# Tidying of the mixer's slot schedule helpers (GLA steps per slot, tile lookup, normalisation slot) and of the vector engine's modulation helper

A Trainium2 kernel in raw Bass, reviewed for correctness before it was run.

## The reference

~~~python
import jax, jax.numpy as jnp
from jax import lax
import numpy as np
D_MODEL = 1024
BATCH = 1
SEQ = 512
DEPTH = 1
DEC_BATCH = 1
DEC_SEQ = 64
PAST_LEN = 256
CHUNK = 64
GLA_HEADS = 4
GLA_DK = 64
GLA_DV = 128
GLA_LOWRANK = 16
GLA_TAU = 16.0
GLA_BLOCK = 16
ATT_HEADS = 8
ATT_KV_HEADS = 2
ATT_HD = 64
IDX_HEADS = 4
IDX_DIM = 64
TOPK_MAX = 256
D_FF = 2816
EPS = 1e-6
GLA_QK = GLA_HEADS * GLA_DK
GLA_V = GLA_HEADS * GLA_DV
ATT_Q = ATT_HEADS * ATT_HD
ATT_KV = ATT_KV_HEADS * ATT_HD
MIX_WIDTH = GLA_V + ATT_Q
IN_WIDTH = 2 * GLA_QK + GLA_V + GLA_LOWRANK + GLA_V + ATT_Q + 2 * ATT_KV + IDX_HEADS * IDX_DIM + IDX_DIM + IDX_HEADS
kernel_name = 'hybrid_gla_dsa_macaron_stream_step'
def _split_points():
    sizes = (GLA_QK, GLA_QK, GLA_V, GLA_LOWRANK, GLA_V, ATT_Q, ATT_KV, ATT_KV, IDX_HEADS * IDX_DIM, IDX_DIM, IDX_HEADS)
    pts, acc = [], 0
    for s in sizes[:-1]:
        acc += s
        pts.append(acc)
    return pts
def _alibi_slopes():
    return jnp.asarray([2.0 ** (-8.0 * (h + 1) / ATT_HEADS) for h in range(ATT_HEADS)], jnp.float32)
def _rmsnorm(x, g):
    xf = x.astype(jnp.float32)
    y = xf * lax.rsqrt(jnp.mean(xf * xf, axis=-1, keepdims=True) + EPS)
    return (y * g.astype(jnp.float32)).astype(x.dtype)
def _swiglu(h, w_gate, w_up, w_down):
    return (jax.nn.silu(h @ w_gate) * (h @ w_up)) @ w_down
def _gla_recurrence(q, k, v, log_a, s0):
    B, L, H, _ = q.shape
    DV = v.shape[-1]
    C = GLA_BLOCK
    pad = (-L) % C
    f32 = jnp.float32
    padw = ((0, 0), (0, pad), (0, 0), (0, 0))
    q, k, v, log_a = (jnp.pad(t.astype(f32), padw) for t in (q, k, v, log_a))
    n = (L + pad) // C
    def to_blocks(t):
        return t.reshape(B, n, C, H, t.shape[-1]).transpose(1, 0, 3, 2, 4)
    qb, kb, vb, gb = (to_blocks(t) for t in (q, k, v, log_a))
    bb = jnp.cumsum(gb, axis=3)
    causal = jnp.tril(jnp.ones((C, C), dtype=bool))
    def step(S, blk):
        qc, kc, vc, bc = blk
        tot = bc[:, :, -1:, :]
        q_dec = qc * jnp.exp(bc)
        k_dec = kc * jnp.exp(-bc)
        k_end = kc * jnp.exp(tot - bc)
        A = jnp.where(causal, jnp.einsum('bhtk,bhsk->bhts', q_dec, k_dec), 0.0)
        o = jnp.einsum('bhtk,bhkv->bhtv', q_dec, S) + jnp.einsum('bhts,bhsv->bhtv', A, vc)
        S = S * jnp.exp(tot)[:, :, 0, :, None] + jnp.einsum('bhsk,bhsv->bhkv', k_end, vc)
        return S, o
    sT, ob = lax.scan(step, s0.astype(f32), (qb, kb, vb, bb))
    o = ob.transpose(1, 0, 3, 2, 4).reshape(B, n * C, H, DV)[:, :L]
    return o, sT
def _gla_mixer(gq, gk, gv, ga, gr, w_a2, b_a, g_gla, s0):
    B, L, _ = gq.shape
    q = gq.reshape(B, L, GLA_HEADS, GLA_DK) * (GLA_DK ** -0.5)
    k = gk.reshape(B, L, GLA_HEADS, GLA_DK)
    v = gv.reshape(B, L, GLA_HEADS, GLA_DV)
    log_a = jax.nn.log_sigmoid((ga @ w_a2 + b_a).astype(jnp.float32)) / GLA_TAU
    log_a = log_a.reshape(B, L, GLA_HEADS, GLA_DK)
    o, sT = _gla_recurrence(q, k, v, log_a, s0)
    o = _rmsnorm(o.astype(gv.dtype), g_gla).reshape(B, L, GLA_V)
    return o * jax.nn.silu(gr), sT.astype(s0.dtype)
def _dsa_block(q, iq, iw, q_pos, k_all, v_all, ik_all, topk):
    B, Q = q.shape[:2]
    Lk = k_all.shape[1]
    f32 = jnp.float32
    k_pos = jnp.arange(Lk, dtype=jnp.int32)
    limit = (q_pos // CHUNK + 1) * CHUNK
    logits = jnp.einsum('bqhd,bld->bqhl', iq.astype(f32), ik_all)
    score = jnp.einsum('bqh,bqhl->bql', iw.astype(f32), jax.nn.relu(logits))
    admissible = k_pos[None, :] < limit[:, None]
    score = jnp.where(admissible[None], score, -jnp.inf)
    _, idx = lax.top_k(score, topk)
    sel_pos = k_pos[idx]
    sel_ok = sel_pos < limit[None, :, None]
    gather = jax.vmap(lambda rows, i: rows[i])
    kg = gather(k_all, idx).astype(f32)
    vg = gather(v_all, idx).astype(f32)
    qg = q.astype(f32).reshape(B, Q, ATT_KV_HEADS, ATT_HEADS // ATT_KV_HEADS, ATT_HD)
    s = jnp.einsum('bqgrd,bqkgd->bqgrk', qg, kg) * (ATT_HD ** -0.5)
    dist = jnp.abs(q_pos[None, :, None] - sel_pos).astype(f32)
    slopes = _alibi_slopes().reshape(ATT_KV_HEADS, ATT_HEADS // ATT_KV_HEADS)
    s = s - slopes[None, None, :, :, None] * dist[:, :, None, None, :]
    s = jnp.where(sel_ok[:, :, None, None, :], s, -jnp.inf)
    p = jax.nn.softmax(s, axis=-1)
    o = jnp.einsum('bqgrk,bqkgd->bqgrd', p, vg)
    return o.reshape(B, Q, ATT_Q).astype(q.dtype)
def _layer(x, c, past_k, past_v, past_ik, s0,
           w_ada, b_ada, g_ffn1, w1_gate, w1_up, w1_down, g_mix, w_in, w_a2, b_a, g_gla,
           g_q, g_k, w_out, g_ffn2, w2_gate, w2_up, w2_down, g_out):
    B, L, _ = x.shape
    P = past_k.shape[1]
    mod = jax.nn.silu(c) @ w_ada + b_ada
    sh1, sc1, gt1, sh2, sc2, gt2, sh3, sc3, gt3 = jnp.split(mod[:, None, :], 9, axis=-1)
    h = _rmsnorm(x, g_ffn1) * (1 + sc1) + sh1
    x = x + 0.5 * gt1 * _swiglu(h, w1_gate, w1_up, w1_down)
    h = _rmsnorm(x, g_mix) * (1 + sc2) + sh2
    z = h @ w_in
    gq, gk, gv, ga, gr, aq, ak, av, iq, ik, iw = jnp.split(z, _split_points(), axis=-1)
    gla_out, sT = _gla_mixer(gq, gk, gv, ga, gr, w_a2, b_a, g_gla, s0)
    q = _rmsnorm(aq.reshape(B, L, ATT_HEADS, ATT_HD), g_q)
    k = _rmsnorm(ak.reshape(B, L, ATT_KV_HEADS, ATT_HD), g_k)
    v = av.reshape(B, L, ATT_KV_HEADS, ATT_HD)
    iq = iq.reshape(B, L, IDX_HEADS, IDX_DIM)
    iw = iw * ((IDX_HEADS * IDX_DIM) ** -0.5)
    k_all = jnp.concatenate([past_k.astype(k.dtype), k], axis=1)
    v_all = jnp.concatenate([past_v.astype(v.dtype), v], axis=1)
    ik_all = jnp.concatenate([past_ik.astype(ik.dtype), ik], axis=1).astype(jnp.float32)
    q_pos = P + jnp.arange(L, dtype=jnp.int32)
    topk = min(TOPK_MAX, (P + L) // 4)
    if L <= CHUNK:
        att = _dsa_block(q, iq, iw, q_pos, k_all, v_all, ik_all, topk)
    else:
        n = L // CHUNK
        def to_chunks(t):
            return t.reshape(B, n, CHUNK, *t.shape[2:]).swapaxes(0, 1)
        att = lax.map(lambda a: _dsa_block(a[0], a[1], a[2], a[3], k_all, v_all, ik_all, topk),
                      (to_chunks(q), to_chunks(iq), to_chunks(iw), q_pos.reshape(n, CHUNK)))
        att = att.swapaxes(0, 1).reshape(B, L, ATT_Q)
    x = x + gt2 * (jnp.concatenate([gla_out, att], axis=-1) @ w_out)
    h = _rmsnorm(x, g_ffn2) * (1 + sc3) + sh3
    x = x + 0.5 * gt3 * _swiglu(h, w2_gate, w2_up, w2_down)
    x = _rmsnorm(x, g_out)
    return x, k, v, ik, sT
def setup_inputs(seed: int = 0) -> dict:
    key = jax.random.key(seed)
    ks = iter(jax.random.split(key, 40))
    f32 = jnp.float32
    def nrm(shape, scale):
        return jax.random.normal(next(ks), shape, f32) * scale
    def gain(shape):
        return 1.0 + 0.02 * jax.random.normal(next(ks), shape, f32)
    D = D_MODEL
    return {
        'x_prompt': nrm((BATCH, SEQ, D), 1.0),
        'x_sample': nrm((DEC_BATCH, DEC_SEQ, D), 1.0),
        'c_prompt': nrm((BATCH, D), 1.0),
        'c_sample': nrm((DEC_BATCH, D), 1.0),
        'cache_k': nrm((DEPTH, DEC_BATCH, PAST_LEN, ATT_KV_HEADS, ATT_HD), 1.0),
        'cache_v': nrm((DEPTH, DEC_BATCH, PAST_LEN, ATT_KV_HEADS, ATT_HD), 1.0),
        'cache_idx_k': nrm((DEPTH, DEC_BATCH, PAST_LEN, IDX_DIM), 1.0),
        'state_gla': nrm((DEPTH, DEC_BATCH, GLA_HEADS, GLA_DK, GLA_DV), 0.5),
        'w_ada': nrm((DEPTH, D, 9 * D), 0.5 * D ** -0.5),
        'b_ada': nrm((DEPTH, 9 * D), 0.02),
        'g_ffn1': gain((DEPTH, D)),
        'w1_gate': nrm((DEPTH, D, D_FF), D ** -0.5),
        'w1_up': nrm((DEPTH, D, D_FF), D ** -0.5),
        'w1_down': nrm((DEPTH, D_FF, D), D_FF ** -0.5),
        'g_mix': gain((DEPTH, D)),
        'w_in': nrm((DEPTH, D, IN_WIDTH), D ** -0.5),
        'w_a2': nrm((DEPTH, GLA_LOWRANK, GLA_QK), GLA_LOWRANK ** -0.5),
        'b_a': nrm((DEPTH, GLA_QK), 0.1),
        'g_gla': gain((DEPTH, GLA_DV)),
        'g_q': gain((DEPTH, ATT_HD)),
        'g_k': gain((DEPTH, ATT_HD)),
        'w_out': nrm((DEPTH, MIX_WIDTH, D), MIX_WIDTH ** -0.5),
        'g_ffn2': gain((DEPTH, D)),
        'w2_gate': nrm((DEPTH, D, D_FF), D ** -0.5),
        'w2_up': nrm((DEPTH, D, D_FF), D ** -0.5),
        'w2_down': nrm((DEPTH, D_FF, D), D_FF ** -0.5),
        'g_out': gain((DEPTH, D)),
    }
def reference(x_prompt, x_sample, c_prompt, c_sample, cache_k, cache_v, cache_idx_k, state_gla,
              w_ada, b_ada, g_ffn1, w1_gate, w1_up, w1_down, g_mix, w_in, w_a2, b_a, g_gla,
              g_q, g_k, w_out, g_ffn2, w2_gate, w2_up, w2_down, g_out):
    yp, ys = x_prompt, x_sample
    Bp = x_prompt.shape[0]
    pk_l, pv_l, pik_l, ps_l = [], [], [], []
    sk_l, sv_l, sik_l, ss_l = [], [], [], []
    empty_k = jnp.zeros((Bp, 0, ATT_KV_HEADS, ATT_HD), x_prompt.dtype)
    empty_ik = jnp.zeros((Bp, 0, IDX_DIM), x_prompt.dtype)
    zero_s = jnp.zeros((Bp, GLA_HEADS, GLA_DK, GLA_DV), state_gla.dtype)
    for l in range(DEPTH):
        params = (w_ada[l], b_ada[l], g_ffn1[l], w1_gate[l], w1_up[l], w1_down[l], g_mix[l], w_in[l],
                  w_a2[l], b_a[l], g_gla[l], g_q[l], g_k[l], w_out[l], g_ffn2[l], w2_gate[l], w2_up[l],
                  w2_down[l], g_out[l])
        yp, k1, v1, i1, s1 = _layer(yp, c_prompt, empty_k, empty_k, empty_ik, zero_s, *params)
        ys, k2, v2, i2, s2 = _layer(ys, c_sample, cache_k[l], cache_v[l], cache_idx_k[l], state_gla[l], *params)
        pk_l.append(k1); pv_l.append(v1); pik_l.append(i1); ps_l.append(s1)
        sk_l.append(k2); sv_l.append(v2); sik_l.append(i2); ss_l.append(s2)
    return (yp, ys,
            jnp.stack(pk_l), jnp.stack(pv_l), jnp.stack(pik_l), jnp.stack(ps_l),
            jnp.stack(sk_l), jnp.stack(sv_l), jnp.stack(sik_l), jnp.stack(ss_l))
_drawn_inputs = setup_inputs
def setup_inputs(seed=0):
    import zlib
    import numpy as np
    out = dict(_drawn_inputs(seed))
    spreads = {}
    factors = {'cache_k': 23.844,
     'state_gla': 3.783,
     'g_ffn1': 8.0,
     'g_gla': 179.603,
     'g_q': 200.0,
     'g_k': 25.048,
     'g_ffn2': 22.531,
     'g_out': 21.742,
     'cache_v': 8.0,
     'cache_idx_k': 6.005}
    for name, (base, spread) in spreads.items():
        noise = np.random.default_rng([zlib.crc32(name.encode()), seed]).standard_normal(out[name].shape)
        drawn = base * np.exp(spread * noise) if base else spread * noise
        out[name] = __import__('jax').numpy.asarray(drawn.astype(out[name].dtype))
    for name, factor in factors.items():
        out[name] = (out[name] * factor).astype(out[name].dtype)
    return out
~~~

## The kernel before

This version passed the check below.

Parts that the change does not touch are left out, as marked.

~~~python
from contextlib import ExitStack
import numpy as np
import concourse.bass as bass
from concourse import mybir
ALU = mybir.AluOpType
ACT = mybir.ActivationFunctionType
F32 = mybir.dt.float32
F32R = mybir.dt.float32r
I32 = mybir.dt.int32
P = 128
D = 1024
KD = D // P
DFF = 2816
NF = DFF // P
NPROMPT = 512
NSAMPLE = 64
T = NPROMPT + NSAMPLE
HALF = T // 2
PAST = 256
LSAMPLE = PAST + NSAMPLE
CREDIT = 2
LAG = 5
SPARE = 2
GLA_HEADS, GLA_DK, GLA_DV, LOWRANK, GBLOCK = 4, 64, 128, 16, 16
TAU = 16.0
HEADS, KV_HEADS, HD = 8, 2, 64
PER_KV = HEADS // KV_HEADS
IDX_HEADS = 4
EPS = 1e-6
TOPK_PROMPT = min(256, NPROMPT // 4)
TOPK_SAMPLE = min(256, LSAMPLE // 4)
INADMISSIBLE = -3.0e38
TAKEN = -3.4e38
DROPPED = -1.0e30
IQ, IK, GA, AK, AV, AQ, GQ, GK, GV, GR = 0, 2, 3, 4, 5, 6, 10, 12, 14, 18
NZ = 22
BESIDE = (9 * KD - 2 * KD) // 2
MIXER_LOADS = 16 * 7
DOWN_PARTS = ((0, 6), (6, 5), (11, 6), (17, 5))
TILES = [(P * i, P, P * (i + 1), TOPK_PROMPT // 8) for i in range(4)] + [(NPROMPT, NSAMPLE, LSAMPLE, TOPK_SAMPLE // 8)]
SAMPLE = 4
CONST_AT = {}
# ... lines 43 to 45 left out
NCONST = sum(w for _, w in CONST_AT.values())
def program(nc, I, O):
    with ExitStack() as ctx:
        at = [-(-nc.sbuf_base // 64) * 64]
        def place(name, shape, dt=F32, offset=None):
            size = 4 * int(np.prod(shape[1:]))
            if offset is None:
# ... lines 53 to 126 left out
        def c(name, rows=P):
            a, w = CONST_AT[name]
            return const[0:rows, a:a + w]
        ident = c("ident")
        qk_sum = c("qk_sum").rearrange("p (j r) -> p j r", j=5)
# ... lines 132 to 136 left out
        acc = ctx.enter_context(nc.psum_tensor("acc", [P, 4, 512], F32))
        aux = ctx.enter_context(nc.psum_tensor("aux", [P, 4, 512], F32))
        def sem(name):
            return ctx.enter_context(nc.semaphore(name))
        def accumulator(b):
            return acc[:, 2 * b:2 * b + 2, 0:HALF]
        def wide(b):
            return aux[:, 2 * b:2 * b + 2, 0:HALF]
        unused_products = aux[:, 2:4, :]
        scaled_x = tmp_a[:, 0, :], tmp_a[:, 1, :], sumsq[:, :]
        def halves(ap):
            return ap.rearrange("p (a n) -> p a n", a=2)
        small_in, x_in, mixer_in = sem("small_in"), sem("x_in"), sem("mixer_in")
        units_in = [sem(f"units_in{n}") for n in range(KD // 2)]
# ... lines 151 to 155 left out
        cond_ready, cond_all_ready, start_sum, ada_step, ada_kept = (
            sem(n) for n in ("cond_ready", "cond_all_ready", "start_sum", "ada_step", "ada_kept"))
        mod_ready, shift_ready = sem("mod_ready"), sem("shift_ready")
        consts_ready, sq_ready, sumsq_ready, ss_ready, rms_ready, rstd_ready, scaled_first, scaled, shifted, h_ready = (
            sem(n) for n in ("consts_ready", "sq_ready", "sumsq_ready", "ss_ready", "rms_ready", "rstd_ready",
                             "scaled_first", "scaled", "shifted", "h_ready"))
        silu_ready, g_full, g_rounded, g_ready, x_part, x_added, square_made = (
            sem(n) for n in ("silu_ready", "g_full", "g_rounded", "g_ready", "x_part", "x_added", "square_made"))
        z_ready, mix_rounded, mix_ready = sem("z_ready"), sem("mix_rounded"), sem("mix_ready")
        iw_made, iw_ready, logit_made, relu_ready, logit_used = (
            sem(n) for n in ("iw_made", "iw_ready", "logit_made", "relu_ready", "logit_used"))
        top_found, top_taken, tick = sem("top_found"), sem("top_taken"), sem("tick")
        za_made, log_ready, decay_ready, exp_ready, gla_in_ready = (
            sem(n) for n in ("za_made", "log_ready", "decay_ready", "exp_ready", "gla_in_ready"))
        qk_sq, qk_ss, qk_rms, qk_rstd, qk_wide, qk_ready = (
            sem(n) for n in ("qk_sq", "qk_ss", "qk_rms", "qk_rstd", "qk_wide", "qk_ready"))
        v_turned, v_ready = sem("v_turned"), sem("v_ready")
        tok_made, tok_ready, block_ready, attn_made, attn_ready, u_made, s_ready, inter_made, o_ready, s_first = (
            sem(n) for n in ("tok_made", "tok_ready", "block_ready", "attn_made", "attn_ready", "u_made",
                             "s_ready", "inter_made", "o_ready", "s_first"))
        o_within, attn_zero, q_zero, q_apart = sem("o_within"), sem("attn_zero"), sem("q_zero"), sem("q_apart")
        gla_sq, gla_ss, gla_ss_kept, gla_rms, gla_rstd, gla_wide = (
            sem(n) for n in ("gla_sq", "gla_ss", "gla_ss_kept", "gla_rms", "gla_rstd", "gla_wide"))
        s_made, s_biased, p_exp, p_ready, pT_made, pT_ready, pv_made, att_ready = (
            sem(n) for n in ("s_made", "s_biased", "p_exp", "p_ready", "pT_made", "pT_ready", "pv_made",
                             "att_ready"))
        y_ready, y_gained, y_pool_ready = sem("y_ready"), sem("y_gained"), sem("y_pool_ready")
        Y_POOL, Y_VECTOR = (1, 3, 6), (0, 2, 4, 5, 7)
        stored, y_stored = sem("stored"), sem("y_stored")
        act_step, vec_step = sem("act_step"), sem("vec_step")
        FFN1, DOWN1, Z0, WOUT, FFN2, DOWN2 = np.cumsum([0, 2 * NF, 4 * KD, NZ, KD, 2 * NF]).tolist()
        SLOTS = len(TILES) * HEADS
        STEPS = T // GBLOCK
        NORM_SLOT = 36
        def gla_steps(m):
            return [2 * m, 2 * m + 1] if m < 4 else [m + 4] if m + 4 < STEPS + 4 else []
        def tile_of(m):
            return (0, 1, 2, 3, 4)[m // HEADS]
        def state_slot(n):
            return (n + n // (NPROMPT // GBLOCK)) % 9
        def first_free(n):
            return n - 7 + n // (NPROMPT // GBLOCK)
        block = ctx.enter_context(nc.Block())
        @block.sync
        def _(sp):
            def load(u, slot, source, nk=KD):
                sp.wait_ge(split, u + 1)
                sp.dma_start(raw[:, slot, 0:nk, :], source.rearrange("p (k n) -> p k n", k=nk)).then_inc(raw_in[slot], 16)
            def load_pair(p):
                for j in range(2):
                    sp.wait_ge(ada_step, p * 4 + (2 * j - 2 + SPARE))
                    sp.dma_start(ada[:, j, :], I["w_ada_rows"][p * 2 + (KD + j)]).then_inc(ada_in[j], 16)
            def load_ffn(n, first, down_first):
                w_gate, w_up, w_down = I[f"w{n}_gate"], I[f"w{n}_up"], I[f"w{n}_down"]
                with sp.Fori(0, NF) as f:
                    load(f * 2 + first, 0, w_gate[f])
                    load(f * 2 + (first + 1), 1, w_up[f])
                    if n == 1:
                        load_pair(f)
                with sp.Fori(0, KD // 2) as i:
                    for j in range(2):
                        for q, (k0, nk) in enumerate(DOWN_PARTS):
                            load(i * 8 + (down_first + 4 * j + q), q % 2, w_down[i * 2 + j][:, k0 * P:(k0 + nk) * P], nk)
                    if n == 1:
                        load_pair(i + NF)
            sp.dma_start(cond[:, :, :], I["cond"]).then_inc(cond_in, 16)
            sp.dma_start(cond_all[:, :, :].rearrange("p s k -> p (s k)"), I["cond_row"].to_broadcast([P, 2 * D])).then_inc(cond_in, 16)
            sp.dma_start(mod[:, :, :], I["b_ada"]).then_inc(small_in, 16)
            sp.dma_start(gains[:, :, :], I["gains"]).then_inc(small_in, 16)
            for n in range(KD // 2):
                sp.dma_start(ada_units[:, 2 * n:2 * n + 2, :, :],
# ... lines 227 to 253 left out
            sp.dma_start(O["state_prompt"], state[:, :, (NPROMPT // GBLOCK) % 9, :]).then_inc(stored, 16)
            sp.wait_ge(s_ready, STEPS)
            sp.dma_start(O["state_sample"], state[:, :, (STEPS + 1) % 9, :]).then_inc(stored, 16)
            with sp.Fori(1, KD // 2) as i:
                for j in range(2):
# ... lines 259 to 269 left out
        def _(pool):
# ... lines 271 to 294 left out
            def scale_tiles(n):
                pool.wait_ge(rstd_ready, 2 * n + 2)
                for k in range(1, KD):
                    if k > 2:
                        pool.wait_ge(shifted, KD * n + k - 2)
                    pool.tensor_tensor(scaled_x[k % 3], x[:, k, :], rstd[:, :], ALU.mult).then_inc(scaled, 1)
            pool.memset(sumsq[:, :], 0.0).then_inc(sumsq_zero, 1)
            pool.wait_ge(sumsq_zero, 1)
# ... lines 303 to 319 left out
            for i, (t0, nt, _, _) in enumerate(TILES):
                for half in range(nt // (4 * GBLOCK)):
# ... lines 322 to 325 left out
                    pool.tensor_tensor(
                        k_block[0:nt, blocks, :],
                        k_tok[0:nt, :].rearrange("p (o n) -> p o n", o=1).to_broadcast([nt, 4, 2 * P]),
                        c("block", nt)[:, blocks].rearrange("p (n o) -> p n o", o=1).to_broadcast([nt, 4, 2 * P]),
                        ALU.mult).then_inc(block_ready, 1)
                    if i == 0 and half == 0:
                        pool.wait_ge(block_ready, 1)
# ... lines 333 to 342 left out
            for n, k in enumerate(Y_POOL):
                pool.wait_ge(y_gained, n + 1)
                pool.tensor_tensor(y[:, k, :], y[:, k, :], rstd[:, :], ALU.mult).then_inc(y_pool_ready, 1)
        @block.scalar
        def _(act):
# ... lines 348 to 360 left out
            def rms(n):
                for half in range(2):
                    act.wait_ge(ss_ready, 2 * n + half + 1)
                    act.activation(rstd[:, HALF * half:HALF * (half + 1)], aux[:, half, 0:HALF], ACT.Sqrt, bias=eps,
                                   scale=1.0 / D).then_inc(rms_ready, 1)
            def norm(n, shift_at):
                act.preload_act_table(ACT.Sqrt)
                rms(n)
                if n == 0:
                    for s in range(2):
                        round_next(s, s)
                    act.wait_ge(shift_ready, 1)
                act.wait_ge(mod_ready, 1 + n)
                for k in range(KD):
                    act.wait_ge(scaled if k else scaled_first, (KD - 1) * n + k if k else n + 1)
                    if KD * n + k >= 2:
                        act.wait_ge(h_ready, KD * n + k - 1)
# ... lines 378 to 429 left out
            act.activation(iw[0:NSAMPLE, 3, :], aux[0:NSAMPLE, 0, 96:128], ACT.Copy,
                           scale=(IDX_HEADS * HD) ** -0.5).then_inc(iw_ready, 1)
            for m in range(4 * IDX_HEADS):
                _, nq, nk, _ = TILES[1 + m // IDX_HEADS]
# ... lines 434 to 450 left out
            act.wait_ge(decay_ready, 1)
            act.activation(exp_q[:, :, :], decay[:, :, :], ACT.Exp, scale=1.0 / TAU).then_inc(exp_ready, 1)
            act.activation(exp_k[:, :, :], decay[:, :, :], ACT.Exp, scale=-1.0 / TAU).then_inc(exp_ready, 1)
            act.activation(etot[:, :, :], decay[:, :, GBLOCK - 1:T:GBLOCK], ACT.Exp, scale=1.0 / TAU).then_inc(exp_ready, 1)
            z_pair(4)
            act.wait_ge(decay_ready, 2)
# ... lines 457 to 463 left out
            act.activation(halves(rstd[0:10, :]), aux[0:10, 2:4, 0:HALF], ACT.Sqrt, bias=eps[0:10, :],
                           scale=1.0 / HD).then_inc(qk_rms, 1)
            with act.Fori(6, GR // 2) as i:
                z_pair(i)
# ... lines 468 to 479 left out
            def gla_out(i):
                t0, nt, _, _ = TILES[i]
                act.wait_ge(inter_made, min(8 * (i + 1), STEPS))
                for j in range(2):
                    ins = act.activation(z[:, GV + 2 * j:GV + 2 * j + 2, t0:t0 + nt],
# ... lines 485 to 522 left out
            for m in range(SLOTS + 1):
                for n in gla_steps(m):
                    gla_step(n)
                if m == NORM_SLOT:
                    act.wait_ge(gla_ss_kept, len(TILES))
                    act.activation(rstd[0:4, :], rstd[0:4, :], ACT.Sqrt, bias=eps[0:4, :],
                                   scale=1.0 / GLA_DV).then_inc(gla_rms, 1)
                if m < SLOTS:
                    _, nq, nk, _ = TILES[tile_of(m)]
# ... lines 532 to 552 left out
            for k in Y_POOL:
                act.activation(y[:, k, :], x[:, k, :], ACT.Copy, scale=gains[:, 3, k:k + 1]).then_inc(y_gained, 1)
        @block.tensor
        def _(pe):
# ... lines 557 to 585 left out
            def ffn(n, first, down_first):
# ... lines 587 to 599 left out
                for j in range(2):
                    pe.wait_ge(g_full if j else silu_ready, NF * n + SPARE)
                    for q, (k0, nk) in enumerate(DOWN_PARTS):
                        if j == 0:
# ... lines 604 to 784 left out
            def weigh(g):
                ti, kv = tile_of(PER_KV * g), g % KV_HEADS
                _, nq, nk, _ = TILES[ti]
                v = v_sample if ti == SAMPLE else v_prompt
                pe.wait_ge(pT_ready, PER_KV * (g + 1))
                if g:
                    pe.wait_ge(att_ready, g)
                last = -(-nk // P) - 1
                for n in range(last + 1):
                    w = min(P, nk - P * n)
                    if nq == P:
                        out, rhs = aux[HD * kv:HD * kv + HD, 2, :], probs_t[0:w, n, :, :].rearrange("p r q -> p (r q)")
                    else:
                        out = aux[HD * kv:HD * kv + HD, 2, :].rearrange("p (r q) -> p r q", r=4)[:, :, 0:nq]
                        rhs = probs_t[0:w, n, :, 0:nq]
# ... lines 800 to 806 left out
            def head_scores(m):
                ti, kv, r = tile_of(m), m % HEADS // PER_KV, m % PER_KV
                t0, nq, nk, _ = TILES[ti]
                rows = slice(HD * kv, HD * kv + HD)
                if m:
                    pe.wait_ge(s_biased, m)
                keys = kT_sample[rows, :] if ti == SAMPLE else z[rows, AK, 0:nk]
                pe.matmul(aux[0:nq, 0, 0:nk], z[rows, AQ + r, t0:t0 + nq], keys, start=True, stop=True).then_inc(s_made, 1)
            head_scores(0)
            for m in range(SLOTS + 1):
# ... lines 817 to 822 left out
                for n in gla_steps(m):
                    if n > gla_steps(m)[0]:
                        gla_addition(n)
                    gla_step(n)
                if m == NORM_SLOT + 2:
                    gla_spread_out(0)
                    gla_spread_out(1)
                if m and m % PER_KV == 0:
                    weigh(m // PER_KV - 1)
                if m == NORM_SLOT + 3:
                    gla_spread_out(2)
                    gla_spread_out(3)
            product_pair(WOUT, mix_ready, 0)
            with pe.Fori(1, KD // 2) as i:
                for j in range(2):
                    pe.wait_ge(x_added, i * 2 + (KD + j - 1 + SPARE))
                    product(i * 2 + (WOUT + j), j, j, h_hi, h_lo, range(KD))
            mean_square(2)
            ffn(2, FFN2, DOWN2)
        @block.vector
        def _(vec):
            steps = [0]
            for s in (x_added, g_full, g_ready, ada_step, ada_kept, top_taken):
                vec.sem_inc(s, SPARE)
            def mark(ins):
                steps[0] += 1
                ins.then_inc(vec_step, 1)
                return steps[0]
            def settle(ins):
                vec.wait_ge(vec_step, mark(ins))
            def modulate(n, scale_at, gate_at):
                wide = gains[:, n, :].rearrange("p (k o) -> p k o", o=1).to_broadcast([P, KD, 2])
                settle(vec.tensor_scalar(scale[:, :, :], mod[:, scale_at:scale_at + KD, :], 1.0, None, ALU.add))
                vec.tensor_tensor(scale[:, :, :], scale[:, :, :], wide, ALU.mult).then_inc(mod_ready, 1)
            def out_gate(gate_at, factor):
                settle(vec.tensor_scalar(gate[:, :, :], mod[:, gate_at:gate_at + KD, :], factor, None, ALU.mult))
            def norm_rstd(n):
                for half in range(2):
                    vec.wait_ge(rms_ready, 2 * n + half + 1)
                    part = rstd[:, HALF * half:HALF * (half + 1)]
                    vec.reciprocal(part, part).then_inc(rstd_ready, 1)
            def norm(n):
                vec.wait_ge(rstd_ready, 2 * n + 2)
                vec.tensor_tensor(scaled_x[0], x[:, 0, :], rstd[:, :], ALU.mult).then_inc(scaled_first, 1)
                for k in range(KD):
                    vec.wait_ge(shifted, KD * n + k + 1)
                    rounded_h = mark(vec.tensor_copy(h_hi[:, k, :], tmp_b[:, k % 2, :]))
                    vec.wait_ge(vec_step, rounded_h)
                    vec.tensor_tensor(h_lo[:, k, :], tmp_b[:, k % 2, :], h_hi[:, k, :].bitcast(F32),
                                      ALU.subtract).then_inc(h_ready, 1)
            def pair(p):
                vec.wait_ge(ada_kept, p + SPARE)
                for j in range(2):
                    vec.wait_ge(ada_in[j], p * 16 + 16)
                    for s in range(2):
                        vec.wait_ge(ada_step, p * 4 + (2 * j + s + SPARE))
                        vec.tensor_tensor_reduce(unused_products, halves(ada[:, j, :]), halves(cond_all[:, s, :]), 1.0, 0.0,
                                                 ALU.mult, ALU.add, ada_part[:, 2 * j + s:2 * j + s + 1]).then_inc(ada_step, 1)
                vec.wait_ge(ada_step, p * 4 + (4 + SPARE))
                units = mod[:, bass.ds(p * 2 + 2 * KD, 2), :].rearrange("p u s -> p (u s)")
                vec.tensor_tensor(units, units, ada_part, ALU.add).then_inc(ada_kept, 1)
            def add_out(d, b, count, made):
                vec.wait_ge(used, made)
                a = accumulator(b)
                for lo, hi, s, last in ((0, HALF, 0, 0), (HALF, NPROMPT, 0, 0), (NPROMPT, T, 1, 1)):
                    part = a[:, lo // HALF, lo % HALF:lo % HALF + hi - lo]
                    xs = x[:, bass.ds(d, 1), lo:hi].rearrange("p o n -> p (o n)")
                    gs = gate[:, bass.ds(d, 1), s:s + 1].rearrange("p o n -> p (o n)")
                    ins = vec.scalar_tensor_tensor(xs, part, gs, xs, ALU.mult, ALU.add)
                    if last:
                        ins.then_inc(x_added, 1)
                    else:
                        ins.then_inc(x_part, 1)
                vec.wait_ge(x_added, count + (1 + SPARE))
                vec.wait_ge(x_part, count * 2 + 2)
                xs = x[:, bass.ds(d, 1), :].rearrange("p o n -> p (o n)")
                vec.tensor_tensor(tmp_b[:, b, :], xs, xs, ALU.mult).then_inc(square_made, 1)
                vec.wait_ge(square_made, count + 1)
                vec.wait_ge(sumsq_ready, count + KD)
# ... lines 902 to 904 left out
            def ffn(n, added):
                down_first = DOWN1 if n == 1 else DOWN2
                done = NF * (n - 1)
                def hidden(f):
                    if n == 1:
                        pair(f)
                    vec.wait_ge(silu_ready, f + (done + 1) + SPARE)
                    vec.wait_ge(used, f * 2 + ((FFN1 if n == 1 else FFN2) + 2 + CREDIT))
                    vec.wait_ge(g_ready, f + done + SPARE)
                    vec.tensor_tensor(halves(tmp_a[:, 1, :]), halves(tmp_a[:, 0, :]), accumulator(1), ALU.mult).then_inc(g_full, 1)
                    vec.wait_ge(g_full, f + (done + 1) + SPARE)
                    hi = g_hi[:, bass.ds(f, 1), :].rearrange("p o n -> p (o n)")
                    lo = g_lo[:, bass.ds(f, 1), :].rearrange("p o n -> p (o n)")
                    vec.tensor_copy(hi, tmp_a[:, 1, :]).then_inc(g_rounded, 1)
                    vec.wait_ge(g_rounded, f + (done + 1))
                    vec.tensor_tensor(lo, tmp_a[:, 1, :], hi.bitcast(F32), ALU.subtract).then_inc(g_ready, 1)
                with vec.Fori(0, NF // 2) as i:
                    for s in range(2):
                        hidden(i * 2 + s)
                if n == 1:
                    vec.wait_ge(ada_kept, NF + SPARE)
                out_gate(2 * KD if n == 1 else 8 * KD, 0.5)
                zero_sumsq()
                with vec.Fori(0, KD // 2) as i:
                    if n == 1:
                        pair(i + NF)
                    for j in range(2):
                        add_out(i * 2 + j, j, i * 2 + (added + j), i * 8 + (down_first + 4 * j + 4 + CREDIT))
            def start_unit(u):
                vec.wait_ge(rows_in[u // 2], 16)
                for s in range(2):
                    if u:
                        vec.wait_ge(start_step, 2 * u + s - 1)
                    vec.tensor_tensor_reduce(acc[:, 2 * s:2 * s + 2, :], halves(ada_rows[:, u, :]), halves(cond_all[:, s, :]),
                                             1.0, 0.0, ALU.mult, ALU.add, start_part[:, u, s:s + 1]).then_inc(start_step, 1)
            vec.wait_ge(cond_all_ready, 1)
            for u in range(KD):
                start_unit(u)
            vec.wait_ge(start_step, 2 * KD)
            vec.wait_ge(small_in, 32)
            settle(vec.tensor_tensor(mod[:, KD:2 * KD, :], mod[:, KD:2 * KD, :], start_part[:, :, :], ALU.add))
            modulate(0, KD, None)
            norm_rstd(0)
            vec.wait_ge(start_sum, 1)
            vec.tensor_tensor(mod[:, 0:KD, :], mod[:, 0:KD, :], aux[:, 2, 0:2 * KD].rearrange("p (u s) -> p u s", s=2),
                              ALU.add).then_inc(shift_ready, 1)
            norm(0)
            ffn(1, 0)
            vec.wait_ge(ada_kept, NF + KD // 2 + SPARE)
            modulate(1, 4 * KD, None)
            norm_rstd(1)
            norm(1)
            with vec.Fori(0, 2) as i:
                pair(i + (NF + KD // 2))
            vec.wait_ge(mixer_in, MIXER_LOADS)
            vec.wait_ge(z_ready, 4 + SPARE)
            mark(vec.tensor_copy(ikT_sample[:, PAST:LSAMPLE], z[:, IK, NPROMPT:T]))
            vec.wait_ge(vec_step, steps[0])
            vec.wait_ge(iw_ready, 1)
            for m in range(4 * IDX_HEADS):
                n, h = m // IDX_HEADS, m % IDX_HEADS
                _, nq, nk, _ = TILES[1 + n]
                vec.wait_ge(relu_ready, m + 1)
                weight = iw[0:nq, n, LOWRANK + h:LOWRANK + h + 1]
                if h == 0:
                    ins = vec.tensor_scalar(score[0:nq, n, 0:nk], tmp_a[0:nq, m % 2, 0:nk], weight, None, ALU.mult)
                else:
                    vec.wait_ge(logit_used, m)
                    ins = vec.scalar_tensor_tensor(score[0:nq, n, 0:nk], tmp_a[0:nq, m % 2, 0:nk], weight,
                                                   score[0:nq, n, 0:nk], ALU.mult, ALU.add)
                ins.then_inc(logit_used, 1)
            vec.wait_ge(logit_used, 4 * IDX_HEADS)
            for n in range(3):
                nk = TILES[1 + n][2]
                mark(vec.memset(score[0:64, n, nk - 64:nk], INADMISSIBLE))
            mark(vec.memset(bias0[:, :], 0.0))
            vec.wait_ge(vec_step, steps[0])
            settle(vec.memset(bias0[0:64, 64:P], DROPPED))
            def top_rounds(start, stop, tiles, before):
                each = len(tiles)
# ... lines 985 to 996 left out
            vec.wait_ge(log_ready, 1)
            settle(vec.tensor_scalar(exp_q[:, :, :], exp_q[:, :, :], 0.0, None, ALU.min))
            settle(vec.tensor_tensor(exp_q[:, :, :], exp_q[:, :, :], exp_k[:, :, :], ALU.subtract))
            for j in range(2):
                settle(vec.tensor_tensor_scan(decay[:, j, :], c("carry"), exp_q[:, j, :], 0.0, ALU.mult, ALU.add))
            vec.sem_inc(decay_ready, 1)
            blocks = decay[:, :, :].rearrange("p j (b n) -> p j b n", n=GBLOCK)
            for j in range(2):
                ins = vec.tensor_tensor(exp_end[:, j, :].rearrange("p (b n) -> p b n", n=GBLOCK),
                                        blocks[:, j, :, GBLOCK - 1:GBLOCK].to_broadcast([P, T // GBLOCK, GBLOCK]),
                                        blocks[:, j, :, :], ALU.subtract)
                settle(ins)
# ... lines 1009 to 1012 left out
            for j, n in enumerate(tiles):
                if j == 4:
                    vec.wait_ge(qk_ss, 1)
                vec.tensor_tensor((tmp_a if j % 4 < 2 else tmp_b)[:, j % 2, :], z[:, n, :], z[:, n, :], ALU.mult).then_inc(qk_sq, 1)
            top_rounds(6, rounds_s, together, 4 * 6)
            vec.wait_ge(qk_rms, 1)
# ... lines 1019 to 1022 left out
            for j, n in enumerate(tiles):
# ... lines 1024 to 1026 left out
                vec.scalar_tensor_tensor(halves(z[:, n, :]), halves(z[:, n, :]), gain_k if j == 0 else gain_q8,
                                         wide(j % 2), ALU.mult, ALU.mult).then_inc(qk_ready, 1)
            vec.wait_ge(qk_ready, 5)
            mark(vec.tensor_copy(kT_sample[:, PAST:LSAMPLE], z[:, AK, NPROMPT:T]))
            vec.wait_ge(exp_ready, 4)
            vec.wait_ge(z_ready, GV + SPARE)
            for j in range(2):
                mark(vec.scalar_tensor_tensor(z[:, GQ + j, :], z[:, GQ + j, :], GLA_DK ** -0.5, exp_q[:, j, :], ALU.mult, ALU.mult))
                mark(vec.tensor_tensor(k_dec[:, j, :], z[:, GK + j, :], exp_k[:, j, :], ALU.mult))
                vec.wait_ge(vec_step, steps[0])
                vec.tensor_tensor(z[:, GK + j, :], z[:, GK + j, :], exp_end[:, j, :], ALU.mult).then_inc(gla_in_ready, 1)
            vec.wait_ge(gla_in_ready, 2)
            mark(vec.memset(state[:, :, 0, :], 0.0))
# ... lines 1040 to 1078 left out
            def tile_squares(i):
                t0, nt, _, _ = TILES[i]
                vec.wait_ge(o_ready, i + 1)
                vec.tensor_tensor(q_half[:, :, :, t0:t0 + nt].rearrange("p j r n -> p (j r) n"), z[:, GV:GV + 4, t0:t0 + nt],
                                  z[:, GV:GV + 4, t0:t0 + nt], ALU.mult).then_inc(gla_sq, 1)
            def gla_finish(h):
                vec.wait_ge(gla_wide, h + 1)
                vec.wait_ge(z_ready, NZ + SPARE)
                vec.scalar_tensor_tensor(halves(z[:, GV + h, :]), halves(z[:, GV + h, :]), gain_gla,
                                         accumulator(h % 2), ALU.mult, ALU.mult).then_inc(gla_in_ready, 1)
                vec.wait_ge(gla_in_ready, 2 + 2 * h + 1)
                vec.tensor_tensor(z[:, GV + h, :], z[:, GV + h, :], z[:, GR + h, :], ALU.mult).then_inc(gla_in_ready, 1)
            def scaled_probs(m):
                _, nq, _, _ = TILES[tile_of(m)]
                nk = TILES[tile_of(m)][2]
                vec.wait_ge(p_exp, m + 1)
                settle(vec.reciprocal(stats[0:nq, m % 2, 3:4], stats[0:nq, m % 2, 2:3]))
                vec.tensor_scalar(tmp_a[0:nq, m % 2, 0:nk], tmp_a[0:nq, m % 2, 0:nk], stats[0:nq, m % 2, 3:4], None,
                                  ALU.mult).then_inc(p_ready, 1)
            vec.wait_ge(attn_zero, 1)
            tile_mask(0)
            def slanted_bias(m):
                ti = tile_of(m)
                if m % HEADS == 0 and ti:
                    selection(ti)
                _, nq, nk, _ = TILES[ti]
                first_dist = 384 - (P * ti if ti != SAMPLE else PAST)
                dist = c("dist", nq)[:, first_dist:first_dist + nk]
                dropped = bias0[0:nq, 0:nk] if ti == 0 else score[0:nq, ti - 1, 0:nk]
                return mark(vec.scalar_tensor_tensor(tmp_b[0:nq, m % 2, 0:nk], dist, -(2.0 ** -(m % HEADS + 1)), dropped,
                                                     ALU.mult, ALU.add))
            slanted = slanted_bias(0)
            for m in range(SLOTS + 1):
                if m:
                    scaled_probs(m - 1)
                if m < SLOTS:
                    _, nq, nk, _ = TILES[tile_of(m)]
                    vec.wait_ge(vec_step, slanted)
                    vec.wait_ge(s_made, m + 1)
                    if m >= 2:
                        vec.wait_ge(pT_made, m - 1)
                    settle(vec.tensor_tensor_reduce(tmp_a[0:nq, m % 2, 0:nk], aux[0:nq, 0, 0:nk], tmp_b[0:nq, m % 2, 0:nk],
                                                    1.0, TAKEN, ALU.add, ALU.max, stats[0:nq, m % 2, 0:1]))
                    vec.tensor_scalar(stats[0:nq, m % 2, 1:2], stats[0:nq, m % 2, 0:1], -1.0, None, ALU.mult).then_inc(s_biased, 1)
                if m + 1 < SLOTS:
                    slanted = slanted_bias(m + 1)
                for n in gla_steps(m):
                    gla_step(n)
                if m == NORM_SLOT + 1:
                    vec.wait_ge(gla_rms, 1)
                    settle(vec.reciprocal(rstd[0:4, :], rstd[0:4, :]))
                    vec.sem_inc(gla_rstd, 1)
                if m in (NORM_SLOT + 3, NORM_SLOT + 4):
                    for h in range(2):
                        gla_finish(h + (0 if m == NORM_SLOT + 3 else 2))
            for k in range(KD):
                source = z[:, GV + k, :] if k < 4 else z[:, AQ + k - 4, :]
                vec.wait_ge(mix_rounded, k + 1)
                vec.tensor_tensor(h_lo[:, k, :], source, h_hi[:, k, :].bitcast(F32), ALU.subtract).then_inc(mix_ready, 1)
            out_gate(5 * KD, 1.0)
            zero_sumsq()
            with vec.Fori(0, KD // 2) as i:
                for j in range(2):
                    add_out(i * 2 + j, j, i * 2 + (KD + j), i * 2 + (WOUT + j + 1 + CREDIT))
            modulate(2, 7 * KD, None)
            norm_rstd(2)
            norm(2)
            vec.wait_ge(stored, 16 * 5)
            ffn(2, 2 * KD)
            norm_rstd(3)
            vec.wait_ge(rstd_ready, 8)
            for k in Y_VECTOR:
                vec.scalar_tensor_tensor(y[:, k, :], x[:, k, :], gains[:, 3, k:k + 1], rstd[:, :], ALU.mult, ALU.mult).then_inc(y_ready, 1)
def constants():
    p = np.arange(P)
    out = np.zeros((P, NCONST), np.float32)
    def put(name, value, rows=P):
        a, w = CONST_AT[name]
        out[0:rows, a:a + w] = np.asarray(value, np.float32).reshape(rows, w)
    put("ident", np.eye(P))
    put("causal", (p[:, None] // GBLOCK == p[None, :] // GBLOCK) & (p[:, None] <= p[None, :]))
    put("block", p[:, None] // GBLOCK == np.arange(8)[None, :])
    put("carry", np.tile(np.arange(T) % GBLOCK != 0, (P, 1)))
    put("dist", np.abs(np.arange(512)[None, :] - 384 - p[:, None]))
    row = np.arange(10)
    tile = np.arange(5)
    belongs = row[None, None, :] == 2 * tile[None, :, None] + p[:, None, None] // HD
    put("qk_sum", belongs)
    put("qk_spread", belongs.transpose(2, 1, 0), 10)
    head = np.arange(4)
    own = np.broadcast_to(head[None, :, None] == head[None, None, :], (P, 4, 4))
    put("gla_sum", own)
    put("gla_spread", own.transpose(2, 1, 0), 4)
    return out
INPUTS = {
    "x": (P, KD, T), "cond": (P, KD, 2), "cond_row": (1, 2 * D), "b_ada": (P, 9 * KD, 2), "gains": (P, 4, KD), "small": (P, 6), "const": (P, NCONST),
    "w_ada_units": (P, KD, D), "w_ada_rows": (8 * KD, P, D), "w_in": (NZ, P, D), "w_a2": (LOWRANK, 2 * P),
    "w_out": (KD, P, D), "w1_gate": (NF, P, D), "w1_up": (NF, P, D), "w1_down": (KD, P, DFF),
# ... lines 1177 to 1179 left out
OUTPUTS = {"yT": (P, KD, T), "kT": (P, T), "vT": (P, T), "ikT": (HD, T), "state_prompt": (P, 2, GLA_DV),
           "state_sample": (P, 2, GLA_DV)}
def laid_out(v):
    v = {n: np.asarray(a) for n, a in v.items()}
    def units(w):
        k, n = w.shape
        return w.reshape(k // P, P, n // P, P).transpose(2, 1, 0, 3).reshape(n // P, P, k)
    def by_partition(a):
        return a.reshape(-1, P).T
    out = {}
    x = np.concatenate([v["x_prompt"][0], v["x_sample"][0]])
# ... lines 1191 to 1193 left out
    out["cond_row"] = c.reshape(1, 2 * D)
    out["b_ada"] = np.repeat(by_partition(v["b_ada"][0])[:, :, None], 2, axis=2)
    out["gains"] = np.stack([by_partition(v[n][0]) for n in ("g_ffn1", "g_mix", "g_ffn2", "g_out")], axis=1)
    b_a = by_partition(v["b_a"][0])
    out["small"] = np.stack([np.tile(v["g_q"][0], 2), np.tile(v["g_k"][0], 2), v["g_gla"][0],
# ... lines 1199 to 1203 left out
    gq, gk, gv, ga, gr, aq, ak, av, iq, ik, iw = np.split(v["w_in"][0], np.cumsum(sizes)[:-1], axis=1)
    paired = aq.reshape(D, KV_HEADS, PER_KV, HD).transpose(0, 2, 1, 3).reshape(D, HEADS * HD)
    padding = np.zeros((D, P - LOWRANK - IDX_HEADS), np.float32)
    out["w_in"] = units(np.concatenate([iq, ik, ik, ga, iw, padding, ak, av, paired, gq, gk, gv, gr], axis=1))
# ... lines 1208 to 1219 left out
def kernel(**inputs):
# ... lines 1221 to 1223 left out
    given = {n: nc.dram_tensor(f"{n}_in", shape, F32, kind="ExternalInput").ap() for n, shape in INPUTS.items()}
    made = {n: nc.dram_tensor(f"{n}_out", shape, F32, kind="ExternalOutput").ap() for n, shape in OUTPUTS.items()}
# ... lines 1226 to 1236 left out
~~~

## The change

The change names the quantities behind the schedule that interleaves the GLA recurrence with the attention heads. `DOUBLED` is the number of leading slots that carry two GLA steps, and `NORM_SLOT` is derived from it and from `STEPS` instead of being written as a literal. `tile_of` becomes a plain integer division. `modulate` loses a parameter it never used, and its local broadcast view gets a name that no longer shadows the `wide` PSUM helper. The emitted instruction stream is meant to stay the same.

~~~diff
--- before.py
+++ after.py
@@ -185,13 +185,14 @@
         act_step, vec_step = sem("act_step"), sem("vec_step")
         FFN1, DOWN1, Z0, WOUT, FFN2, DOWN2 = np.cumsum([0, 2 * NF, 4 * KD, NZ, KD, 2 * NF]).tolist()
         SLOTS = len(TILES) * HEADS
         STEPS = T // GBLOCK
-        NORM_SLOT = 36
+        DOUBLED = 4
+        NORM_SLOT = STEPS + 4 - DOUBLED
         def gla_steps(m):
-            return [2 * m, 2 * m + 1] if m < 4 else [m + 4] if m + 4 < STEPS + 4 else []
+            return [2 * m, 2 * m + 1] if m < DOUBLED else [m + DOUBLED] if m < NORM_SLOT else []
         def tile_of(m):
-            return (0, 1, 2, 3, 4)[m // HEADS]
+            return m // HEADS
         def state_slot(n):
             return (n + n // (NPROMPT // GBLOCK)) % 9
         def first_free(n):
             return n - 7 + n // (NPROMPT // GBLOCK)
@@ -849,12 +850,12 @@
                 ins.then_inc(vec_step, 1)
                 return steps[0]
             def settle(ins):
                 vec.wait_ge(vec_step, mark(ins))
-            def modulate(n, scale_at, gate_at):
-                wide = gains[:, n, :].rearrange("p (k o) -> p k o", o=1).to_broadcast([P, KD, 2])
+            def modulate(n, scale_at):
+                gain = gains[:, n, :].rearrange("p (k o) -> p k o", o=1).to_broadcast([P, KD, 2])
                 settle(vec.tensor_scalar(scale[:, :, :], mod[:, scale_at:scale_at + KD, :], 1.0, None, ALU.add))
-                vec.tensor_tensor(scale[:, :, :], scale[:, :, :], wide, ALU.mult).then_inc(mod_ready, 1)
+                vec.tensor_tensor(scale[:, :, :], scale[:, :, :], gain, ALU.mult).then_inc(mod_ready, 1)
             def out_gate(gate_at, factor):
                 settle(vec.tensor_scalar(gate[:, :, :], mod[:, gate_at:gate_at + KD, :], factor, None, ALU.mult))
             def norm_rstd(n):
                 for half in range(2):
@@ -942,17 +943,17 @@
                 start_unit(u)
             vec.wait_ge(start_step, 2 * KD)
             vec.wait_ge(small_in, 32)
             settle(vec.tensor_tensor(mod[:, KD:2 * KD, :], mod[:, KD:2 * KD, :], start_part[:, :, :], ALU.add))
-            modulate(0, KD, None)
+            modulate(0, KD)
             norm_rstd(0)
             vec.wait_ge(start_sum, 1)
             vec.tensor_tensor(mod[:, 0:KD, :], mod[:, 0:KD, :], aux[:, 2, 0:2 * KD].rearrange("p (u s) -> p u s", s=2),
                               ALU.add).then_inc(shift_ready, 1)
             norm(0)
             ffn(1, 0)
             vec.wait_ge(ada_kept, NF + KD // 2 + SPARE)
-            modulate(1, 4 * KD, None)
+            modulate(1, 4 * KD)
             norm_rstd(1)
             norm(1)
             with vec.Fori(0, 2) as i:
                 pair(i + (NF + KD // 2))
@@ -1139,9 +1140,9 @@
             zero_sumsq()
             with vec.Fori(0, KD // 2) as i:
                 for j in range(2):
                     add_out(i * 2 + j, j, i * 2 + (KD + j), i * 2 + (WOUT + j + 1 + CREDIT))
-            modulate(2, 7 * KD, None)
+            modulate(2, 7 * KD)
             norm_rstd(2)
             norm(2)
             vec.wait_ge(stored, 16 * 5)
             ffn(2, 2 * KD)
~~~

## The check

The check is the build for the chip, then a run in the instruction-level simulator with its race detector on. The run must end, and the outputs must be finite and agree with the reference within bounds. The ways it can end:

A. it passes
B. a data race: two accesses to the same memory (SBUF, PSUM or DRAM) that nothing orders, a PSUM bank conflict among them
C. a semaphore race: a wait that different increments can meet, or an increment or clear that is not ordered with a wait and can change what the wait sees
D. deadlock or hang: instructions wait on each other for ever, whether the build finds the cycle, the simulator stops, or the run times out
E. NaN or inf turns up in an output or on the way
F. wrong values: finite, but they differ from the reference by more than the check allows
G. a read of memory that was never written or still holds another tile's data, or an access out of bounds
H. the build refuses the kernel: no space, an operand or instruction that the hardware rules do not allow, or a check of the builder such as low-precision accumulation
I. the chip stops the program with an error

## The review, before the run

All edits are in Python that runs while the program is being built. The question is whether any value reaching an instruction, a wait or a loop bound differs from the version that passed.

**Slot schedule (highest risk).** Four engines have to agree on `gla_steps` and `NORM_SLOT`. Scalar, tensor and vector visibly walk `for m in range(SLOTS + 1)` with `for n in gla_steps(m)`. A skipped or repeated step would break semaphore counts such as `act.wait_ge(inter_made, min(8 * (i + 1), STEPS))`.
- `T` is 512 + 64 = 576, so `STEPS` = 576 // 16 = 36.
- `NORM_SLOT = STEPS + 4 - DOUBLED` is 36 + 4 - 4 = 36, the old literal.
- For m = 0..3, both versions give [0,1], [2,3], [4,5], [6,7].
- For m = 4..35, the old condition `m + 4 < STEPS + 4` is m < 36, and the new one `m < NORM_SLOT` is also m < 36. Both give [m + 4], that is 8..39.
- For m = 36..40, both give an empty list.

The steps run 0..39 in the same slots. The four past `STEPS` are the pipeline's trailing stages, as before. The tests at `NORM_SLOT`, `+ 1`, `+ 2`, `+ 3` and `+ 4` fall on slots 36..40, all inside `range(41)`. The last one, `m in (NORM_SLOT + 3, NORM_SLOT + 4)`, still reaches slot 40, so all four `gla_finish` calls are emitted.

**Closures.** `gla_steps` now reads `DOUBLED` and `NORM_SLOT`. Both are assigned before the engine blocks call it and are never reassigned in the code shown. No module name `DOUBLED` is visible that the new local could hide.

**`tile_of`.** The old tuple was the identity on 0..4. Valid slots are 0..39, so `m // HEADS` gives 0..4.
- Slot 40 would have raised an error in the old tuple, and the old kernel built, so no call reaches it.
- Slot -1 would have mapped to 4 before and to -1 now, which matters for `ti == SAMPLE`. The visible callers exclude it. `scaled_probs(m - 1)` is under `if m`. `weigh(m // PER_KV - 1)` is under `if m and m % PER_KV == 0`, so g runs 0..9 and `PER_KV * g` runs 0..36. `slanted_bias(m + 1)` is under `if m + 1 < SLOTS`.

**`modulate`.** The removed `gate_at` is not read in the body. Modulations exist for n = 0, 1 and 2 only, and all three calls lose their third argument, so no arity error follows. The calls keep `KD`, `4 * KD` and `7 * KD`.
- The local `wide` becomes `gain`, in both its definition and its single use. A leftover `wide` would have passed the PSUM helper function as an operand, but the multiply reads `scale[:, :, :], gain, ALU.mult`.
- The name is local to the function and does not touch `gain_k`, `gain_q8` or `gain_gla`.
- The `settle` between the add and the multiply stays, so the same-engine read after write on `scale` is still ordered. `mod_ready` is still incremented once per call, three in all, matching `act.wait_ge(mod_ready, 1 + n)`.

**Buffers, PSUM banks and semaphores.** No allocation, access pattern, wait or increment is edited. The banks of `acc` and `aux`, the nine state slots and the `vec_step` counts from `mark` are those of the passing version. Race-detector results and numerics therefore carry over.

**Unwritten reads and space.** No tile or first write moves, and no tensor or semaphore is added.

**Least trusted place.** The hidden callers of `tile_of` (parts of the scalar and tensor loops) deserve the least trust, since a negative slot would now behave differently. The loop bounds, with guards like those at the visible callers, likely leave no route to one.

Chances: A 97%, B 0.5%, C 0.4%, D 0.5%, E 0.2%, F 0.6%, G 0.2%, H 0.5%, I 0.1%.

Forecast: A.

## The result

The version passed the check.

## Which parts matter

Each of these was run through the same check:

- the change without its part at lines 189 to 193 (from `NORM_SLOT = 36`) of the kernel before: passed the check

## Why

The version passes because the edit works on Python values that exist only while the program is built, and each value comes out as it was before.

**The slot schedule.** This is the riskiest place, because scalar, tensor and vector each walk `for m in range(SLOTS + 1)` and must place the same GLA steps in the same slots.
- `T` is 576 and `GBLOCK` is 16, so `STEPS` is 36. `NORM_SLOT = STEPS + 4 - DOUBLED` is then 36, the old literal.
- Slots 0 to 3 give steps 0 to 7 in pairs.
- Slots 4 to 35 give `m + DOUBLED`, that is steps 8 to 39. The old test `m + 4 < STEPS + 4` also ends at slot 35.
- Slots 36 to 40 give none in either form.

The waits that count these steps, such as `act.wait_ge(inter_made, min(8 * (i + 1), STEPS))`, therefore meet the same increments.

**The normalisation after the recurrence.** It occupies slots `NORM_SLOT` to `NORM_SLOT + 4`, which are 36 to 40. The loops end at slot 40, so there is no slack.

Two slips here would have done harm. Neither was run.
- Writing `STEPS + DOUBLED` gives 40. Vector's test `m == NORM_SLOT + 1` would then never hold, so `vec.sem_inc(gla_rstd, 1)` and every `gla_finish` would drop out of the program.
- Setting `DOUBLED` to 3 gives 37. `NORM_SLOT + 4` becomes 41, and the second pair of `gla_finish` calls would be lost.

The new names tie the numbers together, but they do not check that the tail still fits.

**`tile_of`.** The tuple was the identity on 0 to 4, and slots 0 to 39 divide into that range. The two forms part outside that range. From slot 40 on the tuple raised an error, where the division gives 5 or more. For slot -1 neither raises: it gave tile 4 before and gives -1 now, and the test `ti == SAMPLE` would then miss. The callers shown keep clear of a negative slot, with `if m:` before `scaled_probs(m - 1)` and `if m and m % PER_KV == 0:` before `weigh`. A single slash would have given a float, which cannot index `TILES` (not run).

**`modulate`.** The dropped `gate_at` was never read, and all three calls lost their third argument. The renamed view appears in its definition and in its one use. Had the multiply kept `wide`, that name would have meant the PSUM helper function, which is no operand (not run). The `settle` between the add and the multiply on `scale` stays, so the multiply still waits for the add. `mod_ready` still rises once per call.

**What the runs settle.** The full change passed. The change without its schedule part (old lines 189 to 193) passed too, so the `modulate` edit is harmless on its own.

The schedule edit was not run alone. Its harmlessness rests on the full pass and on the counting above. No run compared the emitted instructions, so their identity is read from the code; the bodies of the scalar and tensor loops are only partly printed.

## On a chip

Nothing shown was run on a chip, and by the code the edit changes no instruction, so a chip run leaves open only what the earlier version already left open. The Trainium skill's "VectorE: DVE Perf Modes" page says that consecutive Vector instructions without a semaphore can read stale data; for the edited `modulate`, the `settle` between its two instructions covers this.

## The review in hindsight

The forecast was right. The deciding step was evaluating both forms of the schedule: `NORM_SLOT` as 36 + 4 - 4 = 36, and `m < NORM_SLOT` against `m + 4 < STEPS + 4`, both ending at slot 35. It also checked the far end, where "The last one, `m in (NORM_SLOT + 3, NORM_SLOT + 4)`, still reaches slot 40".

It found the inputs on which the two forms of `tile_of` differ, a negative slot and slot 40, and closed the negative slot with the guards at the visible callers. For slot 40 it used a sound argument that also covers the lines left out: such a call would have raised an error in the old tuple, and the old kernel built. For a negative slot in the lines left out it had only the loop bounds and the guards it took to be there, and it named that as its least trusted place.

The later run without the schedule part agrees with its reading of `modulate`. Its "Four engines have to agree" goes beyond the printed code, which shows three, but nothing in the forecast hung on it. It gave slot 40 and `range(41)` without drawing out that the tail has no spare slot, but for `DOUBLED = 4` that makes no difference.

## What to carry to other kernels

When a literal in a schedule becomes a formula, evaluate the old and new forms at every boundary: first slot, last slot, and the last test that depends on the formula against the loop's end. When a table becomes arithmetic, compare them also on indices where the table would have raised an error or wrapped round, and check that no caller reaches those. When a local name that hid an outer one is renamed, look for uses left behind, since they would silently mean the outer object.
